# A change to a kernel

A Trainium2 kernel in raw Bass. Each change is traced through the code before it is run; then its result is given, and at the end why.

## The inputs

From the reference program:

~~~python
D_MODEL = 1024
BATCH = 1
SEQ = 512
DEPTH = 2
MEM_LEN = 256
D_POOL = D_MODEL // 2
POOL_WINDOWS = (2, 4, 8, 16)
N_POOL_GROUPS = len(POOL_WINDOWS)
POOL_GROUP_DIM = D_POOL // N_POOL_GROUPS
D_SG = D_MODEL // 2
N_SG_HEADS = 4
SG_HEAD_DIM = D_SG // N_SG_HEADS
CHUNK = 128
D_CONV = D_MODEL
CONV_WIDTH = 3
N_XHEADS = 4
XHEAD_DIM = D_MODEL // N_XHEADS
N_GROUPS = 4
EXPERTS_PER_GROUP = 8
N_EXPERTS = N_GROUPS * EXPERTS_PER_GROUP
TOP_K_INNER = 2
D_EXPERT = 512
DISPATCH_BLOCK = 128
N_EVEN = (DEPTH + 1) // 2
N_ODD = DEPTH // 2
ALPHA = (2.0 * DEPTH) ** 0.25
BETA = (8.0 * DEPTH) ** -0.25
LN_EPS = 1e-5
kernel_name = "hybrid_pool_sgate_shortconv_hmoe_deepnorm"
_drawn_inputs = setup_inputs
def setup_inputs(seed: int = 0) -> dict:
    key = jax.random.key(seed)
    ks = iter(jax.random.split(key, 40))
    f32 = jnp.float32
    D = D_MODEL
    def nrm(shape, scale):
        return jax.random.normal(next(ks), shape, f32) * scale
    d_in_even = D_POOL + 2 * D_SG
    return {
        "x": nrm((BATCH, SEQ, D), 1.0),
        "mem": nrm((BATCH, MEM_LEN, D), 1.0),
        "w_in_even": nrm((N_EVEN, D, d_in_even), D ** -0.5),
        "w_pool": nrm((N_EVEN, N_POOL_GROUPS, POOL_GROUP_DIM, POOL_GROUP_DIM), POOL_GROUP_DIM ** -0.5),
        "pool_scale": 1.0 + nrm((N_EVEN, D_POOL), 0.1),
        "ln_v_g": 1.0 + nrm((N_EVEN, D_SG), 0.02),
        "ln_v_b": nrm((N_EVEN, D_SG), 0.02),
        "w_spatial": nrm((N_EVEN, N_SG_HEADS, CHUNK, CHUNK), CHUNK ** -0.5),
        "b_spatial": 1.0 + nrm((N_EVEN, N_SG_HEADS, CHUNK), 0.1),
        "w_out_even": nrm((N_EVEN, D_POOL + D_SG, D), (D_POOL + D_SG) ** -0.5 * BETA),
        "w_in_odd": nrm((N_ODD, D, 3 * D_CONV), D ** -0.5),
        "conv_w": nrm((N_ODD, D_CONV, CONV_WIDTH), CONV_WIDTH ** -0.5),
        "conv_b": nrm((N_ODD, D_CONV), 0.02),
        "w_out_odd": nrm((N_ODD, D_CONV, D), D_CONV ** -0.5 * BETA),
        "wq_x": nrm((DEPTH, D, D), D ** -0.5),
        "wk_x": nrm((DEPTH, D, D), D ** -0.5),
        "wv_x": nrm((DEPTH, D, D), D ** -0.5 * BETA),
        "wo_x": nrm((DEPTH, D, D), D ** -0.5 * BETA),
        "ln_g": 1.0 + nrm((DEPTH, 3, D), 0.02),
        "ln_b": nrm((DEPTH, 3, D), 0.02),
        "wr_group": nrm((DEPTH, D, N_GROUPS), D ** -0.5),
        "br_group": nrm((DEPTH, N_GROUPS), 0.01),
        "wr_expert": nrm((DEPTH, N_GROUPS, D, EXPERTS_PER_GROUP), D ** -0.5),
        "br_expert": nrm((DEPTH, N_GROUPS, EXPERTS_PER_GROUP), 0.01),
        "w1": nrm((DEPTH, N_EXPERTS, D, D_EXPERT), D ** -0.5),
        "w3": nrm((DEPTH, N_EXPERTS, D, D_EXPERT), D ** -0.5),
        "w2": nrm((DEPTH, N_EXPERTS, D_EXPERT, D), D_EXPERT ** -0.5 * BETA),
    }
def setup_inputs(seed=0):
    import zlib
    import numpy as np
    out = dict(_drawn_inputs(seed))
    spreads = {}
    factors = {'ln_v_g': 24.374,
     'ln_v_b': 22.972,
     'conv_b': 5.206,
     'br_group': 47.615,
     'br_expert': 7.54,
     'b_spatial': 3.417}
    for name, (base, spread) in spreads.items():
        noise = np.random.default_rng([zlib.crc32(name.encode()), seed]).standard_normal(out[name].shape)
        drawn = base * np.exp(spread * noise) if base else spread * noise
        out[name] = __import__('jax').numpy.asarray(drawn.astype(out[name].dtype))
    for name, factor in factors.items():
        out[name] = (out[name] * factor).astype(out[name].dtype)
    return out
~~~

## The kernel

This version passes the check below. Parts that the changes do not touch are left out, as marked.

~~~python
from contextlib import ExitStack
import concourse.bass as bass
from concourse import mybir
F32, F32R, I32 = mybir.dt.float32, mybir.dt.float32r, mybir.dt.int32
ALU, ACT, AX = mybir.AluOpType, mybir.ActivationFunctionType, mybir.AxisListType
P = 128
D = 1024
KD = D // P
S = 512
TT = S // P
MEM = 256
MT = MEM // P
# ... lines 13 to 18 left out
EXPERTS = GROUPS * PER_GROUP
# ... lines 20 to 26 left out
PAIRS = EXPERTS // 2
# ... lines 28 to 32 left out
RING = 6
RAW = 2
SPLIT_HALVES = 2
BANKS = 8
PAIR_TILES = 6
XG0, XG1, HA, HB, TA, YA, TB, YB = range(8)
TILE_LAST = (HA, HA, HB, HB, YA, YB)
TILE_SLOT = (4, 5, 2, 3, 1, 0)
AHEAD = ((1, 0, 0, 0, 0, 0), (1, 1, 0, 0, 0, 0))
# ... lines 42 to 45 left out
def schedule():
    jobs, stream = {}, []
    count = [0]
    def job(*name):
        jobs[name] = count[0]
        count[0] += 1
        return jobs[name]
    def tile(kind, what, l, c, *last):
        stream.append((kind, (what, l, c), jobs.get(last)))
# ... lines 55 to 66 left out
        tile("whole" if l else "split", "k", l, c, "k", l, c, 1)
# ... lines 68 to 70 left out
        tile("whole" if l else "split", "v", l, c, "v", l, c, MT - 1)
# ... lines 72 to 75 left out
    def first_pair(l, js):
        for j in js:
            tile("moe", "moe", l, j)
    for l in range(DEPTH):
# ... lines 80 to 107 left out
        for c in range(2):
            for m in range(4):
                job("q", l, c, m)
            tile("split", "q", l, c, "q", l, c, 3)
        job("s", l, 0)
        job("s", l, 1)
        for j in range(8):
            if j + 2 < 8:
                job("s", l, j + 2)
            job("pt", l, j)
        for n in range(8):
            job("o", l, n)
        proj_rows(l, "wo")
        xt_jobs(3 * l + 2, [2])
        job("route", l, 2)
        if l == 0:
            k_tile(1, 0)
        xt_jobs(3 * l + 2, [3])
        job("route", l, 3)
        if l == 0:
            k_tile(1, 1)
            first_pair(l, (0, 1))
        job("rank", l)
        if l == 0:
            v_tile(1, 0)
            first_pair(l, (2, 3))
        job("table", l)
        if l == 0:
            v_tile(1, 1)
            tile("ahead", "ahead", l, 0, "route", l, TT - 1)
            first_pair(l, (4, 5))
        else:
            first_pair(l, [4])
            tile("ahead", "ahead", l, 1, "o", l, KD - 1)
            first_pair(l, (5, 0, 1, 2, 3))
            tile("ahead", "ahead", l, 0, "route", l, TT - 1)
        jobs["moe", l] = count[0]
        tile("pairs", "moe", l, None)
        count[0] += BANKS * PAIRS
        for t in range(TT):
            for c in range(2):
                job("sum", l, t, c)
        if l + 1 < DEPTH:
            xt_jobs(3 * l + 3, range(TT))
    return jobs, stream
def place_tiles(jobs, stream):
    uses, release = [0] * RING, [None] * RING
    tile_slots, splits, moe_uses = {}, {}, {}
    raws = 0
    for kind, name, last in stream:
        if kind in ("split", "whole"):
            slot = raws % RAW
            raws += 1
            free = release[slot]
            if kind == "split":
                number = len(splits)
                splits[name] = (number, last)
                release[slot] = ("split", number)
                for n in range(2):
                    release[RAW + 2 * (number % 2) + n] = ("filled", last)
            else:
                release[slot] = ("filled", last)
        elif kind == "moe":
            l, j = name[1:]
            slot = TILE_SLOT[j]
            moe_uses.setdefault(l, {})[slot] = uses[slot]
            free = release[slot]
        elif kind == "ahead":
            tile_slots[name] = (None, None, ("filled", last))
            continue
        else:
            l = name[1]
            for j, slot in enumerate(TILE_SLOT):
                uses[slot] += PAIRS - 1 - AHEAD[l][j]
                release[slot] = ("filled", jobs["moe", l] + BANKS * (PAIRS - 1) + TILE_LAST[j])
            continue
        uses[slot] += 1
        tile_slots[name] = (slot, uses[slot], free)
    return tile_slots, splits, moe_uses
def count_highs():
    done, total = {}, 0
    for l in range(DEPTH):
        for step, n in ((("xt", 3 * l), 2 * TT), (("mix", l), TT if l else KD), (("mem", l), 0 if l else 1), (("xt", 3 * l + 1), 2 * TT), (("o", l), KD)):
            total += n
            done[step] = total
    return done
class Signals:
    def __init__(self, landed, filled, drained, gathered, silu, index_ready, stored, pool_step,
                 job0, slot_uses, ahead, runs, pair0, pairs):
        self.landed, self.filled, self.drained = landed, filled, drained
        self.gathered, self.silu, self.index_ready, self.stored = gathered, silu, index_ready, stored
        self.pool_step = pool_step
        self.ahead = ahead
        self.job0, self.slot_uses, self.pair0, self.pairs = job0, slot_uses, pair0, pairs
        self.rounds = pairs // 2
        self.runs = runs
        self.gathered0 = (self.rounds + 1) * runs
        self.silu0 = 2 * pairs * runs
        self.index0 = ((self.rounds + 1) * runs, self.rounds * runs)
        self.stored0 = self.rounds * runs
        self.step0 = (pairs + 2) * runs
    def bank(self, j):
        return (self.job0 + j) % BANKS
    def wait_filled(self, eng, j, p, before=0):
        eng.wait_ge(self.filled[self.bank(j)], (self.job0 + j) // BANKS + 1 - before + p)
    def wait_drained(self, eng, j, p, before=0):
        eng.wait_ge(self.drained[self.bank(j)], (self.job0 + j) // BANKS + 1 - before + p)
def trunk(nc, x, mem, w_in_even, w_pool, pool_scale, ln_v_g, ln_v_b, w_spatial, b_spatial,
          w_out_even, w_in_odd, conv_w, conv_b, w_out_odd, wq_x, wk_x, wv_x, wo_x,
          ln_g, ln_b, wr_group, br_group, wr_expert, br_expert, w1, w3, w2, out):
    jobs, stream = schedule()
    tile_slots, splits, moe_uses = place_tiles(jobs, stream)
    highs_done = count_highs()
    with ExitStack() as ctx:
        def sb(name, shape, dt=F32):
            return ctx.enter_context(nc.sbuf_tensor(name, shape, dt))
        def sem(name):
            return ctx.enter_context(nc.semaphore(name))
        def parts(name, at_, chunks, width):
            return nc.alloc_sbuf_tensor_at(name, [P, chunks, width], F32R, offset=at_)
        def next_at():
            return (nc.sbuf_base + 31) // 32 * 32
        ring_at = next_at()
        ring = sb("ring", [P, RING, KD * HALF])
        xs = sb("xs", [P, TT, D])
        area_x_at = next_at()
        area_x = sb("area_x", [P, 4096])
        area_a_at = next_at()
        area_a = sb("area_a", [P, 4096])
        area_b_at = next_at()
        area_b = sb("area_b", [P, 4160])
        slot_bytes = 4 * KD * HALF
        w_hi = [parts(f"w_hi{n}", ring_at + (RAW + 2 * n) * slot_bytes, KD, HALF) for n in range(2)]
        w_lo = [parts(f"w_lo{n}", ring_at + (RAW + 2 * n + 1) * slot_bytes, KD, HALF) for n in range(2)]
        mem_hi = parts("mem_hi", area_b_at, KD, MEM)
        mem_lo = parts("mem_lo", area_b_at + 4 * KD * MEM, KD, MEM)
        x_hi, x_lo = parts("x_hi", area_x_at, KD, S), parts("x_lo", area_a_at, KD, S)
        o_hi, o_lo = parts("o_hi", area_a_at, KD, S), parts("o_lo", area_b_at, KD, S)
        area_kv = sb("area_kv", [P, 4096])
        area_e = sb("area_e", [P, 2560])
        work = sb("work", [P, 2, D])
        gb = sb("gb", [P, 2, D])
        ident = sb("ident", [P, P])
        ones = sb("ones", [P, P])
        before = sb("before", [P, P])
        wr = sb("wr", [P, KD, NROUTE])
        br = sb("br", [P, NROUTE])
        stats = sb("stats", [P, 12])
        mean_var = [sb(f"mean_var{n}", [P, 2]) for n in range(2)]
        var_eps = [sb(f"var_eps{n}", [P, 1]) for n in range(2)]
        rstd = [sb(f"rstd{n}", [P, 1]) for n in range(2)]
        minus_half = sb("minus_half", [P, 1])
        pscale = sb("pscale", [P, 4])
        inv_count = sb("inv_count", [P, PAD])
        convw = sb("convw", [P, KD, 3])
        convb = sb("convb", [P, KD])
        smax = sb("smax", [P, 2, 2])
        nsmax = sb("nsmax", [P, 2, 2])
        ssum = sb("ssum", [P, 2, 2])
        srec = sb("srec", [P, 2, 2])
        iota_e = sb("iota_e", [P, EXPERTS])
        first_more = sb("first_more", [P, EXPERTS])
        iota_s = sb("iota_s", [P, SLOTS])
        number_a = sb("number_a", [P, 2 * TT])
        place = sb("place", [P, 2 * TT], I32)
        place_lo = sb("place_lo", [P, 2 * TT], I32)
        gates = sb("gates", [P, TT, 2])
        raw = sb("raw", [P, BLOCKS], I32)
        to_row = sb("to_row", [P, BLOCKS], I32)
# ... lines 277 to 281 left out
        ps = ctx.enter_context(nc.psum_tensor("ps", [P, BANKS, HALF], F32))
        tile_ahead = [area[:, :].rearrange("p (k n) -> p k n", k=KD) for area in (area_x, area_kv)]
# ... lines 284 to 319 left out
        slot = small(TT * EXPERTS).rearrange("p (t e) -> p t e", t=TT)
# ... lines 321 to 342 left out
        landed = [sem(f"slot_landed{n}") for n in range(RING)]
        filled = [sem(f"bank_filled{n}") for n in range(BANKS)]
        drained = [sem(f"bank_drained{n}") for n in range(BANKS)]
# ... lines 346 to 351 left out
        ahead_landed = [sem(f"ahead_landed{j}") for j in range(2)]
# ... lines 353 to 370 left out
        mixt_ready = sem("mixt_ready")
        chosen_ready = sem("chosen_ready")
        place_ready = sem("place_ready")
        gate_in_ready = sem("gate_in_ready")
        gate_exp_ready = sem("gate_exp_ready")
        rows_known = sem("rows_known")
        more_known = sem("more_known")
        xg_cleared = sem("xg_cleared")
        x_stored = sem("x_stored")
        y_landed = [sem(f"y_landed{t}") for t in range(TT)]
        diag_set = sem("diag_set")
        row_centred = sem("row_centred")
        out_stored = sem("out_stored")
        pool_step = sem("pool_step")
        index_seen = sem("index_seen")
        gathered = [sem(f"gathered{u}") for u in range(2)]
        silu_done = sem("silu_done")
        index_ready = [[sem(f"index_ready{u}{b}") for b in "ab"] for u in range(2)]
        stored = [[sem(f"stored{u}{b}") for b in "ab"] for u in range(2)]
        main, rest = [], []
        for l in range(DEPTH):
            main.append(Signals(landed, filled, drained, gathered, silu_done, index_ready, stored, pool_step,
                                jobs["moe", l], moe_uses[l], AHEAD[l], l, 0, PAIRS))
            m = f"more{l}"
            rest.append(Signals([sem(f"{m}_landed{n}") for n in range(RING)],
                                [sem(f"{m}_filled{n}") for n in range(BANKS)],
                                [sem(f"{m}_drained{n}") for n in range(BANKS)],
                                [sem(f"{m}_gathered{u}") for u in range(2)], sem(f"{m}_silu"),
                                [[sem(f"{m}_index{u}{b}") for b in "ab"] for u in range(2)],
                                [[sem(f"{m}_stored{u}{b}") for b in "ab"] for u in range(2)],
                                sem(f"{m}_step"), BANKS, [0] * RING, (0,) * PAIR_TILES, 0, PAIRS, MORE_PAIRS))
        def wait_filled(eng, *name):
            eng.wait_ge(filled[jobs[name] % BANKS], jobs[name] // BANKS + 1)
        def wait_drained(eng, *name):
            eng.wait_ge(drained[jobs[name] % BANKS], jobs[name] // BANKS + 1)
        def bank(*name):
            return ps[:, jobs[name] % BANKS, :]
        def is_drained(*name):
            return drained[jobs[name] % BANKS], 1
        def tile_view(slot, k):
            return ring[:, slot, 0:k * (KD * HALF // k)].rearrange("p (k n) -> p k n", k=k)
        split_chunks = KD // SPLIT_HALVES
        def split_number(what, l, c):
            return splits[what, l, c][0]
        def wait_pair_free(eng, number):
            if number >= 2:
                last = next(j for n, j in splits.values() if n == number - 2)
                eng.wait_ge(filled[last % BANKS], last // BANKS + 1)
        block = ctx.enter_context(nc.Block())
        @block.sync
        def _(sp):
            def halves(w, cols):
                return w.rearrange("(k p) n -> p k n", p=P)[:, :, cols]
            def cut(c):
                return slice(c * HALF, (c + 1) * HALF)
            source = {}
            for c, what in enumerate(("pool_a", "gate_u", "gate_v")):
                source[what, 0, 0] = halves(w_in_even[0], cut(c))
            for c in range(2):
                source["mix", 0, c] = halves(w_out_even[0], cut(c))
                source["mix", 1, c] = halves(w_out_odd[0], cut(c))
                for n, what in enumerate(("bg", "cg", "z")):
                    source[what, 1, c] = halves(w_in_odd[0], cut(2 * n + c))
                for l in range(DEPTH):
                    for what, w in (("q", wq_x), ("k", wk_x), ("v", wv_x), ("wo", wo_x)):
                        source[what, l, c] = halves(w[l], cut(c))
            def wait_free(free):
                if free and free[0] == "filled":
                    sp.wait_ge(filled[free[1] % BANKS], free[1] // BANKS + 1)
                elif free:
                    sp.wait_ge(w_lo_set, SPLIT_HALVES * (free[1] + 1))
            def expert_rows(w, l, e, k):
                return w[l, bass.ds(e, 1)].rearrange("o (p k) n -> p (o k) n", k=k)
            def load_expert(l, sig, j, blocks):
                a, b = blocks
                w, e, k = ((w1, a, 8), (w3, a, 8), (w1, b, 8), (w3, b, 8), (w2, a, 4), (w2, b, 4))[j]
                slot = TILE_SLOT[j]
                sp.dma_start(tile_view(slot, k), expert_rows(w, l, e, k)).then_inc(sig.landed[slot], 16)
            def load_pair(l, sig, i, blocks, js=range(PAIR_TILES)):
                for j in js:
                    sig.wait_filled(sp, TILE_LAST[j], i, before=1)
                    load_expert(l, sig, j, blocks)
            def wait_stored(sig):
                for u in range(2):
                    for b in range(2):
                        sp.wait_ge(sig.stored[u][b], 16 * (sig.stored0 + sig.rounds))
            def load_outputs(l):
                wait_stored(main[l])
                for t in range(TT):
                    sp.dma_start(y_pair[t], y_dram[l].rearrange("(t p r) n -> t p (r n)", p=P, r=4)[t]).then_inc(y_landed[t], 16)
            def load_x(t):
                sp.dma_start(xs[:, t, :], x[0, t * P:(t + 1) * P, :]).then_inc(x_landed[t], 16)
            for n, (kind, name, _) in enumerate(stream):
                l = name[1]
                if n == 0:
                    load_x(0)
                    for half, signal in enumerate((half_landed, landed[tile_slots[name][0]])):
                        ks = slice(half * split_chunks, (half + 1) * split_chunks)
                        sp.dma_start(tile_view(tile_slots[name][0], KD)[:, ks, :], source[name][:, ks, :]).then_inc(signal, 16)
                    for t in range(1, TT):
                        load_x(t)
                    continue
                if n == 2:
                    sp.dma_start(mem_rows[:, :, :], mem[0].rearrange("(m p) d -> p m d", p=P)).then_inc(mem_landed, 16)
                if kind in ("split", "whole"):
                    slot, _, free = tile_slots[name]
                    wait_free(free)
                    sp.dma_start(tile_view(slot, KD), source[name]).then_inc(landed[slot], 16)
                    if name == ("cg", 1, 0):
                        load_outputs(0)
                elif kind == "moe":
                    wait_free(tile_slots[name][2])
                    load_expert(l, main[l], name[2], (0, 1))
                elif kind == "ahead":
                    wait_free(tile_slots[name][2])
# ... lines 486 to 494 stand in the diff
                        with sp.Fori(0, MORE_PAIRS) as i:
                            a = sp.value_load(more[0:1, bass.ds(2 * i + 1, 1)], min_val=0, max_val=EXPERTS - 1)
                            b = sp.value_load(more[0:1, bass.ds(2 * i + 2, 1)], min_val=0, max_val=EXPERTS - 1)
                            load_pair(l, rest[l], i, (a, b))
                        for j in set(TILE_LAST):
                            rest[l].wait_filled(sp, j, MORE_PAIRS - 1)
                        wait_stored(rest[l])
                    if l + 1 == DEPTH:
                        load_outputs(l)
            for t in range(TT):
                sp.wait_ge(x_ready, TT * (3 * DEPTH - 1) + t + 1)
                sp.dma_start(out[0, t * P:(t + 1) * P, :], xs[:, t, :]).then_inc(out_stored, 16)
            sp.wait_ge(out_stored, 16 * TT)
        @block.tensor
        def _(pe):
            order = [0]
            def begin(*name):
                n = jobs[name]
                assert n == order[0], name
                order[0] += 1
                if n >= BANKS:
                    pe.wait_ge(drained[n % BANKS], n // BANKS)
                return ps[:, n % BANKS, :], filled[n % BANKS]
            def weights(what, l, c):
                slot, uses, _ = tile_slots[what, l, c]
                pe.wait_ge(landed[slot], 16 * uses)
                return tile_view(slot, KD)
            known = set()
            def split_product(dst, tile, x_known, operands, w_low_last=False):
                number = split_number(*tile)
                passes = ((0, 0), (1, 0), (0, 1)) if w_low_last else ((0, 0), (0, 1), (1, 0))
                for n, (x_low, w_low) in enumerate(passes):
                    if n == 0 or x_low:
                        x_known(x_low)
                    for k in range(KD):
                        if k % split_chunks == 0 and not x_low and (number, w_low, k) not in known:
                            known.add((number, w_low, k))
                            pe.wait_ge(w_lo_set if w_low else w_hi_set, SPLIT_HALVES * number + k // split_chunks + 1)
                        stationary, moving = operands(k, x_low, w_low)
                        mm = pe.matmul(dst, stationary, moving, start=(n == 0 and k == 0),
                                       stop=(n == 2 and k == KD - 1))
                return mm
            def columns(name, tile, m, x_known):
                turn = split_number(*tile) % 2
                dst, done = begin(*name)
                split_product(dst, tile, x_known, lambda k, x_low, w_low: (
                    (w_hi, w_lo)[w_low][turn][:, k, m * P:(m + 1) * P], (x_hi, x_lo)[x_low][:, k, :])).then_inc(done, 1)
            def rows(name, tile, parts_, t, x_known, w_low_last=False):
                turn = split_number(*tile) % 2
                dst, done = begin(*name)
                split_product(dst, tile, x_known, lambda k, x_low, w_low: (
                    parts_[x_low][:, k, t * P:(t + 1) * P], (w_hi, w_lo)[w_low][turn][:, k, :]), w_low_last)\
                    .then_inc(done, 1)
            def mem_known(low):
                if ("mem", low) not in known:
                    known.add(("mem", low))
                    pe.wait_ge(mem_lo_set if low else hi_set, 1 if low else highs_done["mem", 0])
            def xt_known(site, ts=range(TT)):
                def wait(low):
                    if ("xt", site, low, ts[-1]) in known:
                        return
                    known.add(("xt", site, low, ts[-1]))
                    if not low:
                        pe.wait_ge(hi_set, highs_done["xt", site] - 2 * (TT - 1 - ts[-1]))
                    else:
                        for t in ts:
                            for g in range(2):
                                wait_drained(pe, "xt", site, t, g)
                return wait
# ... lines 564 to 664 left out
                t, hp = j // 2, j % 2
                dst, done = begin("s", l, j)
                for h in range(2):
                    for k in range(2):
                        n = 2 * (2 * hp + h) + k
                        mm = pe.matmul(dst[:, h * MEM:(h + 1) * MEM], qt[:, n, t * P:(t + 1) * P], kt[:, n, :],
                                       start=(k == 0), stop=(k == 1))
                mm.then_inc(done, 1)
            def attention(l):
                for c in range(2):
                    for m in range(4):
                        columns(("q", l, c, m), ("q", l, c), m, xt_known(3 * l + 1))
                for c in range(2):
                    for j in range(2):
                        wait_drained(pe, "k", l, c, j)
                    for m in range(4):
                        wait_drained(pe, "q", l, c, m)
                scores(l, 0)
                scores(l, 1)
                for j in range(8):
                    if j + 2 < 8:
                        scores(l, j + 2)
                    pe.wait_ge(p_ready, 8 * l + j + 1)
                    transposes(("pt", l, j), [work[:, j % 2, q * P:(q + 1) * P] for q in range(4)])
                for c in range(2):
                    for m in range(MT):
                        wait_drained(pe, "v", l, c, m)
                for j in range(8):
                    wait_drained(pe, "pt", l, j)
                for n in range(8):
                    dst, done = begin("o", l, n)
                    for m in range(MT):
                        mm = pe.matmul(dst, va[:, m, n * P:(n + 1) * P], pt[:, n // 2, m, :],
                                       start=(m == 0), stop=(m == MT - 1))
                    mm.then_inc(done, 1)
                def mixed(low, t, c):
                    if (t, c) != ROWS_ORDER[0]:
                        return
                    if not low:
                        pe.wait_ge(hi_set, highs_done["o", l])
                    else:
                        for n in range(8):
                            wait_drained(pe, "o", l, n)
                rows_both(l, "wo", (o_hi, o_lo), mixed)
            def route(l, t):
                wait_xt(3 * l + 2, [t])
                pe.wait_ge(router_landed, 16 * 5 * (l + 1))
                dst, done = begin("route", l, t)
                for k in range(KD):
                    mm = pe.matmul(dst[:, 0:NROUTE], xt[:, k, t * P:(t + 1) * P], wr[:, k, :],
                                   start=(k == 0), stop=(k == KD - 1))
                mm.then_inc(done, 1)
            def rank(l):
                pe.wait_ge(chosen_ready, l + 1)
                dst, done = begin("rank", l)
                width = (TT + 1) * EXPERTS
                pe.matmul(dst[:, 0:width], before[:, :], chosen, start=True, stop=False)
                for b in range(1, TT + 1):
                    mm = pe.matmul(dst[:, b * EXPERTS:width], ones[:, :], chosen[:, 0:width - b * EXPERTS],
                                   start=False, stop=(b == TT))
                mm.then_inc(done, 1)
            def slot_table(l):
                pe.wait_ge(place_ready, l + 1)
                dst, done = begin("table", l)
                for n in range(2 * TT):
                    mm = pe.matmul(dst[:, 0:BLOCKS], at_slot[:, n, :], at_block[:, n, :],
                                   start=(n == 0), stop=(n == 2 * TT - 1))
                mm.then_inc(done, 1)
            def pair(sig, u, i):
                p = 2 * i + u
                def tile(j, k):
                    slot = TILE_SLOT[j]
                    if sig.ahead[j] and isinstance(i, int) and u == 1:
                        pe.wait_ge(ahead_landed[j], 16 if j else 16 * (sig.runs + 1))
                        return tile_ahead[j]
                    apart = 0 if isinstance(i, int) else sig.ahead[j]
                    pe.wait_ge(sig.landed[slot], 16 * (sig.slot_uses[slot] + 1 - apart + p))
                    return tile_view(slot, k)
                def bank_of(j):
                    sig.wait_drained(pe, j, p, before=1)
                    return ps[:, sig.bank(j), :]
                pe.wait_ge(sig.gathered[u], 16 * (sig.gathered0 + 1 + i))
                for j in (XG0, XG1):
                    dst = bank_of(j)
                    for q in range(4):
                        k = 4 * (j - XG0) + q
                        mm = pe.transpose(dst[:, q * P:(q + 1) * P], xg[u][:, k:D:KD], ident[:, :])
                    mm.then_inc(sig.filled[sig.bank(j)], 1)
                sig.wait_drained(pe, XG0, p)
                sig.wait_drained(pe, XG1, p)
                for b, j in enumerate((HA, HB)):
                    ws = [tile(2 * b, 8), tile(2 * b + 1, 8)]
                    dst = bank_of(j)
                    for k in range(KD):
                        for half in range(2):
                            mm = pe.matmul(dst[half * SLOTS:(half + 1) * SLOTS, :],
                                           xgt[:, k, b * SLOTS:(b + 1) * SLOTS], ws[half][:, k, :],
                                           start=(k == 0), stop=(k == KD - 1))
                    mm.then_inc(sig.filled[sig.bank(j)], 1)
                for b, (jh, jt, jy) in enumerate(((HA, TA, YA), (HB, TB, YB))):
                    pe.wait_ge(ident_set, 2)
                    sig.wait_drained(pe, jh, p)
                    dst = bank_of(jt)
                    for q in range(4):
                        mm = pe.transpose(dst[:, q * SLOTS:(q + 1) * SLOTS], hid[b][:, q * P:(q + 1) * P],
                                          ident[0:SLOTS, 0:SLOTS])
                    mm.then_inc(sig.filled[sig.bank(jt)], 1)
                    w = tile(4 + b, 4)
                    sig.wait_drained(pe, jt, p)
                    dst = bank_of(jy)
                    for q in range(4):
                        for half in range(2):
                            mm = pe.matmul(dst[half * SLOTS:(half + 1) * SLOTS, :], hidt[b][:, q, :],
                                           w[:, q, half * HALF:(half + 1) * HALF], start=(q == 0), stop=(q == 3))
                    mm.then_inc(sig.filled[sig.bank(jy)], 1)
            def experts(l):
                for u in range(2):
                    pair(main[l], u, 0)
                with pe.Fori(1, main[l].rounds) as i:
                    for u in range(2):
                        pair(main[l], u, i)
                order[0] += BANKS * PAIRS
                pe.wait_ge(more_known, l + 1)
                count = pe.value_load(more[0:1, 0:1], min_val=0, max_val=MORE_BLOCKS - 1)
                with pe.If(count > 0):
                    for j in range(BANKS):
                        main[l].wait_drained(pe, j, PAIRS - 1)
                    for n in range(BANKS):
                        pe.sem_inc(rest[l].filled[n], 1)
                        pe.sem_inc(rest[l].drained[n], 1)
                    with pe.Fori(0, rest[l].rounds) as i:
                        for u in range(2):
                            pair(rest[l], u, i)
                    for j in range(BANKS):
                        rest[l].wait_drained(pe, j, MORE_PAIRS - 1)
            def sums(l):
                pe.wait_ge(diag_set, l + 1)
                for t in range(TT):
                    for c in range(2):
                        dst, _ = begin("sum", l, t, c)
                        pe.matmul(dst, diag[:, 2 * TT, :], xs[:, t, c * HALF:(c + 1) * HALF], start=True, stop=False)
                for t in range(TT):
                    pe.wait_ge(y_landed[t], 16 * (l + 1))
                    for c in range(2):
                        n = jobs["sum", l, t, c] % BANKS
                        for e in range(2):
                            mm = pe.matmul(ps[:, n, :], diag[:, 2 * t + e, :],
                                           y_pair[t][:, e * D + c * HALF:e * D + (c + 1) * HALF], start=False, stop=(e == 1))
                        mm.then_inc(filled[n], 1)
            pe.wait_ge(ident_set, 2)
            for l in range(DEPTH):
                if l == 0:
                    even_mixer()
                else:
                    odd_mixer()
                if l == 0:
                    for c in range(2):
                        split_keys(c)
                    for c in range(2):
                        split_values(c)
                transpose_x(3 * l + 1, range(TT))
                attention(l)
                transpose_x(3 * l + 2, [2])
                route(l, 2)
                if l == 0:
                    keys(1, 0)
                transpose_x(3 * l + 2, [3])
                route(l, 3)
                if l == 0:
                    keys(1, 1)
                rank(l)
                if l == 0:
                    values(1, 0)
                slot_table(l)
                if l == 0:
                    values(1, 1)
                experts(l)
                sums(l)
                if l + 1 < DEPTH:
                    transpose_x(3 * l + 3, range(TT))
        @block.scalar
        def _(act):
            def drain(name, dst, src, func=ACT.Copy, **how):
                wait_filled(act, *name)
                act.activation(dst, src, func, **how).then_inc(*is_drained(*name))
            def high(dst, src, func=ACT.Copy, **how):
                act.activation(dst, src, func, **how).then_inc(hi_set, 1)
            def high_xt(site, ts=range(TT)):
                for t in ts:
                    for g in range(2):
                        wait_filled(act, "xt", site, t, g)
                        high(x_hi[:, 4 * g:4 * g + 4, t * P:(t + 1) * P],
# ... lines 857 to 863 left out
            def split_weights(what, l, c):
                number = split_number(what, l, c)
                slot, uses, _ = tile_slots[what, l, c]
                wait_pair_free(act, number)
                for n in range(SPLIT_HALVES):
                    if number == 0 and n == 0:
                        act.wait_ge(half_landed, 16)
                    else:
                        act.wait_ge(landed[slot], 16 * uses)
                    ks = slice(n * split_chunks, (n + 1) * split_chunks)
                    act.activation(w_hi[number % 2][:, ks, :], tile_view(slot, KD)[:, ks, :], ACT.Copy).then_inc(w_hi_set, 1)
# ... lines 875 to 957 left out
            def pair(sig, u, i):
                p = 2 * i + u
                for j in (XG0, XG1):
                    sig.wait_filled(act, j, p)
                    g = 4 * (j - XG0)
                    act.activation(xgt[:, g:g + 4, :], ps[:, sig.bank(j), :].rearrange("p (q s) -> p q s", q=4),
                                   ACT.Copy).then_inc(sig.drained[sig.bank(j)], 1)
                for b, j in enumerate((HA, HB)):
                    sig.wait_filled(act, j, p)
                    act.activation(silu_sb[b], ps[0:SLOTS, sig.bank(j), :], ACT.Silu).then_inc(sig.silu, 1)
                for b, j in enumerate((TA, TB)):
                    sig.wait_filled(act, j, p)
                    act.activation(hidt[b], ps[:, sig.bank(j), 0:4 * SLOTS].rearrange("p (q s) -> p q s", q=4),
                                   ACT.Copy).then_inc(sig.drained[sig.bank(j)], 1)
            def experts(l):
                with act.Fori(0, main[l].rounds) as i:
                    for u in range(2):
                        pair(main[l], u, i)
                act.wait_ge(more_known, l + 1)
                count = act.value_load(more[0:1, 0:1], min_val=0, max_val=MORE_BLOCKS - 1)
                with act.If(count > 0):
                    with act.Fori(0, rest[l].rounds) as i:
                        for u in range(2):
                            pair(rest[l], u, i)
# ... lines 982 to 1014 left out
        def _(dve):
# ... lines 1016 to 1045 left out
            def split_weights(what, l, c):
                number = split_number(what, l, c)
                slot, uses, _ = tile_slots[what, l, c]
                wait_pair_free(dve, number)
                for n in range(SPLIT_HALVES):
                    ks = slice(n * split_chunks, (n + 1) * split_chunks)
                    dve.wait_ge(w_hi_set, SPLIT_HALVES * number + n + 1)
                    dve.tensor_tensor(w_lo[number % 2][:, ks, :], tile_view(slot, KD)[:, ks, :],
                                      w_hi[number % 2][:, ks, :].bitcast(F32), ALU.subtract).then_inc(w_lo_set, 1)
            def layer_norm(site, residual, ahead=False, between=lambda t: None):
# ... lines 1056 to 1059 left out
                def end(t, begun):
# ... lines 1061 to 1070 left out
                    for signal, value in read[t][len(pieces):]:
                        dve.wait_ge(signal, value)
# ... lines 1073 to 1076 left out
                for t in range(1, TT):
                    if ahead:
# ... lines 1079 to 1101 left out
            def from_experts(l):
                def residual(t):
# ... lines 1104 to 1106 left out
                    for c in range(2):
                        n = jobs["sum", l, t, c]
                        read.append((drained[n % BANKS], n // BANKS + 1))
# ... lines 1110 to 1225 left out
            def router(l):
# ... lines 1227 to 1267 left out
                link(dve.scalar_tensor_tensor(out=slot, in0=rank_hi, scalar=0.0, in1=base_n.unsqueeze(1).broadcast_to(rows),
                                              op0=ALU.is_gt, op1=ALU.mult))
                link(dve.tensor_tensor(slot, slot, rank_hi, ALU.add))
                link(dve.tensor_tensor(slot, slot, iota_e[:, :].unsqueeze(1).broadcast_to(rows), ALU.add))
                link(dve.scalar_tensor_tensor(out=slot, in0=rank_i, scalar=float(SLOTS), in1=slot, op0=ALU.mult, op1=ALU.add))
                for c in range(2):
                    link(dve.tensor_tensor(cand, oh[c], slot, ALU.mult))
# ... lines 1275 to 1312 left out
            def pair(sig, u, i):
                p = 2 * i + u
                for b, j in enumerate((HA, HB)):
                    dve.wait_ge(sig.silu, sig.silu0 + 2 * p + b + 1)
                    dve.tensor_tensor(hid[b].rearrange("s (q p) -> s p q", q=4),
                                      silu_sb[b].rearrange("s (p q) -> s p q", q=4),
                                      ps[SLOTS:P, sig.bank(j), :].rearrange("s (p q) -> s p q", q=4), ALU.mult)\
                       .then_inc(sig.drained[sig.bank(j)], 1)
                for b, j in enumerate((YA, YB)):
                    dve.wait_ge(sig.index_ready[u][b], sig.index0[u] + i + 1)
                    sig.wait_filled(dve, j, p)
                    dve.tensor_copy(ysb[u][b], ps[:, sig.bank(j), :]).then_inc(sig.drained[sig.bank(j)], 1)
            def experts(l):
                with dve.Fori(0, main[l].rounds) as i:
                    for u in range(2):
                        pair(main[l], u, i)
                dve.wait_ge(more_known, l + 1)
                count = dve.value_load(more[0:1, 0:1], min_val=0, max_val=MORE_BLOCKS - 1)
                with dve.If(count > 0):
                    with dve.Fori(0, rest[l].rounds) as i:
                        for u in range(2):
                            pair(rest[l], u, i)
# ... lines 1335 to 1339 left out
            for l in range(DEPTH):
# ... lines 1341 to 1360 left out
                if l + 1 < DEPTH:
                    split_weights("cg", 1, 0)
                    layer_norm(3 * l + 2, from_experts(l), ahead=True)
                    for t in range(TT):
                        low_xt(3 * l + 3, t)
                else:
                    layer_norm(3 * l + 2, from_experts(l), ahead=True)
        @block.gpsimd
        def _(pool):
# ... lines 1370 to 1418 left out
            def step(l, sig, u, i):
# ... lines 1420 to 1423 left out
                for b in range(2):
                    if u or sig.stored0 or not isinstance(i, int):
# ... lines 1426 to 1434 left out
            def pairs(l, sig):
# ... lines 1436 to 1441 left out
                with pool.Fori(1, sig.rounds) as i:
                    for u in range(2):
                        step(l, sig, u, i)
                for u in range(2):
                    pool.wait_ge(sig.gathered[u], 16 * (sig.gathered0 + 1 + sig.rounds))
                    for b in range(2):
                        pool.wait_ge(sig.stored[u][b], 16 * (sig.stored0 + sig.rounds))
                        pool.wait_ge(sig.index_ready[u][b], sig.index0[u] + sig.rounds + 1 - u)
            def experts(l):
                pairs(l, main[l])
# ... lines 1452 to 1458 left out
            pool.affine_select(out=before[:, :], in_=ones[:, :], compare_op=ALU.is_gt, fill=0.0, base=0,
# ... lines 1460 to 1500 left out
_INS = ["x", "mem", "w_in_even", "w_pool", "pool_scale", "ln_v_g", "ln_v_b", "w_spatial", "b_spatial",
        "w_out_even", "w_in_odd", "conv_w", "conv_b", "w_out_odd", "wq_x", "wk_x", "wv_x", "wo_x",
        "ln_g", "ln_b", "wr_group", "br_group", "wr_expert", "br_expert", "w1", "w3", "w2"]
# ... lines 1504 to 1518 left out
~~~

## The check

Each version is built for the chip and then run in the instruction-level simulator with its race detector on. The run must end, and the outputs must be finite and agree with the reference within bounds. A version can fail by a data race, a semaphore race, a deadlock, NaN or inf, wrong values, a read of memory that it has not written, or a refusal by the build. The simulator fills memory that was never written with NaN and refuses most reads of bytes that still belong to an earlier tile.

## Change 1, to the kernel above

~~~diff
--- before.py
+++ after.py
@@ -486,9 +486,12 @@
                     j = name[2]
                     sp.dma_start(tile_ahead[j], expert_rows((w1, w3)[j], l, 2, 8)).then_inc(ahead_landed[j], 16)
                 else:
-                    load_pair(l, main[l], 1, (2, 3), [j for j in range(PAIR_TILES) if not AHEAD[l][j]])
-                    with sp.Fori(2, PAIRS) as i:
-                        load_pair(l, main[l], i, (2 * i, 2 * i + 1))
+                    early = [j for j in range(PAIR_TILES) if AHEAD[l][j]]
+                    others = [j for j in range(PAIR_TILES) if not AHEAD[l][j]]
+                    with sp.Fori(1, PAIRS - 1) as i:
+                        load_pair(l, main[l], i, (2 * i + 2, 2 * i + 3), early)
+                        load_pair(l, main[l], i, (2 * i, 2 * i + 1), others)
+                    load_pair(l, main[l], PAIRS - 1, (2 * PAIRS - 2, 2 * PAIRS - 1), others)
                     sp.wait_ge(more_known, l + 1)
                     count = sp.value_load(more[0:1, 0:1], min_val=0, max_val=MORE_BLOCKS - 1)
                     with sp.If(count > 0):
~~~

### Trace

1. The diff has one hunk, in the sync engine's `pairs` branch.
   - `early`/`others` split the six tile kinds by `AHEAD[l]`. For l=0 `early` is [0]; for l=1 it is [0, 1].
   - The first trip, which was a separate call for pair 1, moves into a loop over i = 1..PAIRS-2.
   - Each trip loads `early` tiles with blocks (2i+2, 2i+3), then `others` with (2i, 2i+1).
   - A tail call loads `others` for pair PAIRS-1.
   - Touched: ring slots 4, 5, 2, 3, 1, 0, their `landed` semaphores, and waits on `filled`.

2. Trip counts come first. EXPERTS = 4*8 = 32, so PAIRS = 16. Before, `early` tiles were loaded for pairs 2..15, which is 14 loads. Now i = 1..14 loads pairs 2..15, again 14. `others` ran for pairs 1..15; now trips 1..14 plus the tail give 15. The totals agree with `uses[slot] += PAIRS - 1 - AHEAD[l][j]`, and the last block index is 2*14+3 = 31, in bounds. No count is off.

3. Can the new order hang? On trip i every load waits through `sig.wait_filled(sp, TILE_LAST[j], i, before=1)`, that is, `filled[bank] >= (job0+j)//8 + i`. This is met when pair i-1 has filled that bank. Trip 1 needs pair 0, whose tiles were loaded by the `moe` entries. Pair 1 then needs the `ahead` tiles, sent earlier, and `others` from trip 1. The tail waits on pair 14, whose tiles came in earlier trips. No cycle appears.

4. Who uses slot 4 (j=0) for l=0? In the PE's `tile`, `if sig.ahead[j] and isinstance(i, int) and u == 1` sends pair 1 to `tile_ahead[0]`. Pair 0 and every pair from 2 on read the ring with `pe.wait_ge(sig.landed[slot], 16 * (sig.slot_uses[slot] + 1 - apart + p))`, where `apart` is 1 in the loop. With U for `slot_uses[4]`, pair 0 wants 16*(U+1), pair 2 wants 16*(U+2), and pair 3 wants 16*(U+3).

5. Trip i=1 sends the w1 tile of block 4 (pair 2) into slot 4 after pair 0's HA is filled. Is the slot free then? HA's increment follows the last matmul that reads slot 4 for pair 0, and pair 1 reads the ahead area. This first early load is safe.

6. Trip i=2 computes blocks (6, 7), the tile of pair 3, again for `TILE_SLOT[0]` = 4. Its wait is pair 1's HA. But the slot holds, or is still receiving, the tile of pair 2. Does anything before this DMA show that pair 2 has read it? Pair 2's HA would be the `i=3, before=1` value, one larger than what is waited for. The loads of trip 1 and trip 2 on j=2,3 wait only for pair 1's HB at most. Nothing orders pair 2's read ahead of pair 3's write.

7. Could the PE side order it? Pair 2 waits only for 16*(U+2), and then its HA matmuls read `ws[0][:, k, :]` from slot 4. Pair 3's DMA writes the same 4*KD*HALF bytes per partition with no wait on those matmuls. The read and the write are unordered.

8. Is even pair 2's own DMA known to have landed when pair 3's is issued? Pair 1 does not wait on `landed[4]`, because it takes the ahead tile, so pair 1's HA carries no news of it. Two writes to slot 4 can be in flight. The Trainium skill says DMAs through one engine or queue are not ordered in their writes, and that only the full completion count is. Both also raise `landed[4]`.

9. A middle trip, i=8: the early load is pair 9's tile, waiting on pair 7's HA, while pair 8 is still to read slot 4. The last trip, i=14, sends pair 15's tile after pair 13's HA, ahead of pair 14's read. The overlap recurs on every trip from 2. For l=1 slots 4 and 5 both have it. The `others` tiles keep their old one-pair distance and close: pair i's load follows pair i-1's last read.

10. Operand forms are unchanged: `bass.ds` on 2i+2 plus `expert_rows` is the same DMA shape as before. No build refusal shows.

11. Weighing: the missing order is certain on every schedule. Pair 3's DMA conflicts with pair 2's DMA write and with pair 2's matmul reads of slot 4. Wrong values in pair 2 would follow if neither were caught. The forecast is a data race on ring slot 4 in layer 0, at trip i=2.

Verdict before the run: it fails with a data race (chance of passing: 3 in 100).

### Result

The version failed with a data race.

~~~text
RaceCondition: Single-core race (core 0)
WRITE(ring) without proper synchronization with prior op WRITE(ring) that updates slot_landed4 to 272, but this WRITE only waited on slot_landed4 >= 256. Both are SDMA packets (numbered per (queue, engine) ring, over the whole run, in the order their producers registered them): prior is packets on HWDGE queue of SP (qSPDynamicHW) engines 0,1,2,3,4,5,6,7,8,9,10,11,12,13,14,15 (#143 on engine 0); current is packets on HWDGE queue of SP (qSPDynamicHW) engines 0,1,2,3,4,5,6,7,8,9,10,11,12,13,14,15 (#149 on engine 0): same ring (engine 0), but no packet from #143 up to (not including) #149 carries  [cut]
Prior Instruction I-312 :  SP DMACopy out=[dt.float32@ring_set+16384:[[24576, 128], [1, 4096]], R64[SP_bcreg0_lo:SP_bcreg0_hi]] in=[dt.float32@in_w1_dram_set:R[SP_tmp_310][[4096, 128], [1, 4096]], R64[SP_bcreg0_lo:SP_bcreg0_hi]] queue=qSPDynamicHW mode=Copy oob_is_err=True cce_op=AluOpType.bypass single_packet=False ant_dge_precooked=True  update:S[slot_landed4]+=16
Current Instruction I-312 :  SP DMACopy out=[dt.float32@ring_set+16384:[[24576, 128], [1, 4096]], R64[SP_bcreg0_lo:SP_bcreg0_hi]] in=[dt.float32@in_w1_dram_set:R[SP_tmp_310][[4096, 128], [1, 4096]], R64[SP_bcreg0_lo:SP_bcreg0_hi]] queue=qSPDynamicHW mode=Copy oob_is_err=True cce_op=AluOpType.bypass single_packet=False ant_dge_precooked=True  update:S[slot_landed4]+=16
~~~

## Why change 1 failed

Another version passed the same check. Against the failing version (the hunks that bear on the fault; 3 others are left out):

~~~diff
--- before.py
+++ after.py
@@ -441,15 +441,16 @@
                     sp.wait_ge(w_lo_set, SPLIT_HALVES * (free[1] + 1))
             def expert_rows(w, l, e, k):
                 return w[l, bass.ds(e, 1)].rearrange("o (p k) n -> p (o k) n", k=k)
-            def load_expert(l, sig, j, blocks):
+            def load_expert(l, sig, j, blocks, apart=False):
                 a, b = blocks
                 w, e, k = ((w1, a, 8), (w3, a, 8), (w1, b, 8), (w3, b, 8), (w2, a, 4), (w2, b, 4))[j]
                 slot = TILE_SLOT[j]
-                sp.dma_start(tile_view(slot, k), expert_rows(w, l, e, k)).then_inc(sig.landed[slot], 16)
-            def load_pair(l, sig, i, blocks, js=range(PAIR_TILES)):
+                place_, signal = (tile_ahead[j], ahead_landed[j]) if apart else (tile_view(slot, k), sig.landed[slot])
+                sp.dma_start(place_, expert_rows(w, l, e, k)).then_inc(signal, 16)
+            def load_pair(l, sig, p, blocks, js=range(PAIR_TILES), apart=False):
                 for j in js:
-                    sig.wait_filled(sp, TILE_LAST[j], i, before=1)
-                    load_expert(l, sig, j, blocks)
+                    sig.wait_filled(sp, TILE_LAST[j], p, before=1)
+                    load_expert(l, sig, j, blocks, apart)
             def wait_stored(sig):
                 for u in range(2):
                     for b in range(2):
@@ -483,14 +484,15 @@
                     load_expert(l, main[l], name[2], (0, 1))
                 elif kind == "ahead":
                     wait_free(tile_slots[name][2])
-                    j = name[2]
-                    sp.dma_start(tile_ahead[j], expert_rows((w1, w3)[j], l, 2, 8)).then_inc(ahead_landed[j], 16)
+                    load_expert(l, main[l], name[2], (2, 3), apart=True)
                 else:
                     early = [j for j in range(PAIR_TILES) if AHEAD[l][j]]
                     others = [j for j in range(PAIR_TILES) if not AHEAD[l][j]]
-                    with sp.Fori(1, PAIRS - 1) as i:
-                        load_pair(l, main[l], i, (2 * i + 2, 2 * i + 3), early)
-                        load_pair(l, main[l], i, (2 * i, 2 * i + 1), others)
+                    with sp.Fori(1, PAIRS // 2) as i:
+                        for u in range(2):
+                            p = 2 * i + (u - 1)
+                            load_pair(l, main[l], p, (4 * i + 2 * u, 4 * i + (2 * u + 1)), early, apart=(u == 1))
+                            load_pair(l, main[l], p, (4 * i + (2 * u - 2), 4 * i + (2 * u - 1)), others)
                     load_pair(l, main[l], PAIRS - 1, (2 * PAIRS - 2, 2 * PAIRS - 1), others)
                     sp.wait_ge(more_known, l + 1)
                     count = sp.value_load(more[0:1, 0:1], min_val=0, max_val=MORE_BLOCKS - 1)
@@ -737,11 +739,10 @@
                 p = 2 * i + u
                 def tile(j, k):
                     slot = TILE_SLOT[j]
-                    if sig.ahead[j] and isinstance(i, int) and u == 1:
-                        pe.wait_ge(ahead_landed[j], 16 if j else 16 * (sig.runs + 1))
+                    if sig.ahead[j] and u == 1:
+                        pe.wait_ge(ahead_landed[j], 16 * (sig.ahead0[j] + 1 + i))
                         return tile_ahead[j]
-                    apart = 0 if isinstance(i, int) else sig.ahead[j]
-                    pe.wait_ge(sig.landed[slot], 16 * (sig.slot_uses[slot] + 1 - apart + p))
+                    pe.wait_ge(sig.landed[slot], 16 * (sig.slot_uses[slot] + 1 + (i if sig.ahead[j] else p)))
                     return tile_view(slot, k)
                 def bank_of(j):
                     sig.wait_drained(pe, j, p, before=1)
~~~

`load_pair(l, main[l], i, (2 * i + 2, 2 * i + 3), early)` loads pair i+1 but waits only for pair i-1's HA. Slot 4 still belongs to pair i, except on trip 1, where pair 1 uses the ahead area. The original waited on pair i-1 before loading pair i.

Offset 16384 = 4*4096 is slot 4. Layer 0 raises its semaphore 1+14 = 15 times (240) and layer 1's pair 0 makes 256. So 272 is layer 1's trip 1 (pair 2's w1), and the current write is trip 2 (pair 3's). Its wait, pair 1's HA, uses only ahead tiles in layer 1, because `AHEAD[1]` covers j=0 and j=1. It therefore proves nothing beyond 256.

Layer 0 was likely not reported because pair 1's HA waits on `landed[5]`, queued after the early load; likewise pair 2's read follows pair 3's tile. That is ordered, but reads the wrong tile.

The repair sends odd pairs' early tiles to `tile_ahead` with `ahead_landed`; their ring writes for pair 2i wait for pair 2i-2's HA, the slot's last reader. This is a cure. The deciding rule is from the code: a slot's refill must wait for its last reader. A chip would be harmed: pair 2 can multiply by pair 3's weights.

The trace in hindsight. Step 6 decided it: pair 3's write waits on pair 1's HA while slot 4 holds pair 2's tile. Step 8 found the write-write pair that the message names.

Step 7, "The read and the write are unordered", is false for layer 0: pair 2's HA also waits on `landed[5]`, whose DMA follows pair 3's slot 4 load, and the skill's strongly ordered increment puts that write first.

Step 8, "pair 1's HA carries no news of it", is false for layer 0, where pair 1 waits on `landed[5]`, queued after; it holds for layer 1.

Step 11, "in layer 0, at trip i=2", is false: 272 = 16*17 is layer 1.

So step 8's "Two writes to slot 4 can be in flight" also holds for layer 1 only. This is absent from the passing version, where slot 4's refill for pair 2i follows pair 2i-2's full wait.

To carry over. When a prefetch is moved one pair earlier, check that its wait names the last reader of the slot's present tile, and work out each layer separately, since another tile's landing wait may order the DMAs there yet leave the wrong data.
